# A change to a kernel

A Trainium2 kernel in Tile. Each change is traced through the code before it is run; then its result is given, and at the end why.

## The inputs

From the reference program:

~~~python
D_MODEL = 1024
BATCH = 1
SEQ = 512
DEPTH = 1
PLE_DIM = 256
EPS = 1e-6
SSD_HEADDIM = 64
SSD_INNER = D_MODEL
SSD_HEADS = SSD_INNER // SSD_HEADDIM
SSD_GROUPS = 2
SSD_STATE = 128
SSD_CONV = 4
SSD_CHUNK = 128
SSD_CONV_CH = SSD_INNER + 2 * SSD_GROUPS * SSD_STATE
CONF_CH = D_MODEL
CONF_KERNEL = 31
OFF_XBC = SSD_INNER
OFF_DT = OFF_XBC + SSD_CONV_CH
OFF_GLU = OFF_DT + SSD_HEADS
OFF_GATE = OFF_GLU + 2 * CONF_CH
N_IN = OFF_GATE + 2 * D_MODEL
N_GROUPS = 4
EXPERTS_PER_GROUP = 8
N_EXPERTS = N_GROUPS * EXPERTS_PER_GROUP
TOP_K = 2
D_EXPERT = 512
MOE_BLOCK = 256
kernel_name = 'hybrid_ssd_conformer_hmoe_block'
~~~

The reference program's inputs, by name, type and shape:

~~~text
x: float32 [1, 512, 1024]
p: float32 [1, 1, 512, 256]
norm_mix_g: float32 [1, 1024]
w_in: float32 [1, 1024, 6672]
ssd_conv_w: float32 [1, 4, 1536]
ssd_conv_b: float32 [1, 1536]
ssd_dt_bias: float32 [1, 16]
ssd_a_log: float32 [1, 16]
ssd_d: float32 [1, 16]
ssd_norm_g: float32 [1, 1024]
w_ssd_out: float32 [1, 1024, 1024]
conf_dw_w: float32 [1, 31, 1024]
conf_dw_b: float32 [1, 1024]
conf_ln_g: float32 [1, 1024]
conf_ln_b: float32 [1, 1024]
w_conf_out: float32 [1, 1024, 1024]
w_o: float32 [1, 1024, 1024]
norm_ffn_g: float32 [1, 1024]
router_group_w: float32 [1, 1024, 4]
router_group_b: float32 [1, 4]
router_expert_w: float32 [1, 1024, 32]
router_expert_b: float32 [1, 32]
expert_w_gate: float32 [1, 32, 1024, 512]
expert_w_up: float32 [1, 32, 1024, 512]
expert_w_down: float32 [1, 32, 512, 1024]
norm_ple_g: float32 [1, 1024]
w_ple_gate: float32 [1, 1024, 1024]
w_ple_proj: float32 [1, 256, 1024]
final_norm_g: float32 [1024]
~~~

## The kernel

This version passes the check below. Parts that the changes do not touch are left out, as marked.

~~~python
from collections import defaultdict
from contextlib import ExitStack
import concourse.bass as bass
import concourse.tile as tile
from concourse import mybir
from concourse._compat import with_exitstack
F32 = mybir.dt.float32
F32R = mybir.dt.float32r
BF = mybir.dt.bfloat16
I32 = mybir.dt.int32
AF = mybir.ActivationFunctionType
OP = mybir.AluOpType
AX = mybir.AxisListType
D = 1024
T = 512
NT = T // 128
KD = D // 128
# ... lines 18 to 24 left out
OFF_GLU = OFF_DT + NH
OFF_GATE = OFF_GLU + 2 * D
NEXP = 32
NGRP = 4
PER = 8
DE = 512
SL = 64
EG = 4
PLE = 256
CK = 31
_CH = {}
_o = 0
for _n, _w in (("mix", 8), ("c4w", 48), ("c4b", 12), ("ssdg", 8), ("dww", 8 * CK), ("dwb", 8),
# ... lines 38 to 45 left out
for _g in PLAN:
    _q = []
    for _i, _t in enumerate(_g):
        _b = len(CAP)
        if _t == "s":
            if _q[-1][-1][3] == SL // 2 and _q[-1][-1][2] == 0:
                _q[-1].append((_b, 0, SL // 2, SL // 2))
            else:
                _q.append([(_b, 0, 0, SL // 2)])
            CAP.append(SL // 2)
        else:
            _q.extend([(_b, SL * _m, 0, SL)] for _m in range(int(_t)))
            CAP.append(SL * int(_t))
    GROUPS.append(_q)
assert len(CAP) == NEXP and all(len(_q) == EG for _q in GROUPS)
RANK = [0] * NEXP
# ... lines 62 to 67 stand in the diff
    _CST[_n] = (_o, _w)
    _o += _w
NCST = _o
class Parts:
    def __init__(self, tiles, n):
        self.tiles = tiles
        self.n = n
# ... lines 75 to 84 stand in the diff
    def st(shape, dt, tag, bufs=1):
        return sb.tile(shape, dt, name=tag, tag=tag, bufs=bufs)
    def acc():
        return ps.tile([128, 512], F32, name="acc", tag="acc", bufs=6)
    def acc2():
# ... lines 90 to 95 stand in the diff
        o = _CH[n][0]
        return chv[:, o + i:o + i + w]
    rwv = st([128, rowv.shape[1]], F32, "rowv")
    nc.gpsimd.dma_start(rwv, rowv.to_broadcast([128, rowv.shape[1]]))
    ident = st([128, 128], F32, "ident")
    nc.gpsimd.memset(ident, 0.0)
    nc.gpsimd.affine_select(out=ident, in_=ident, compare_op=OP.not_equal, fill=1.0, base=0,
                            pattern=[[-1, 128]], channel_multiplier=1)
    tri = st([128, 128], F32, "tri")
    nc.gpsimd.memset(tri, 1.0)
    nc.gpsimd.affine_select(out=tri, in_=tri, compare_op=OP.is_ge, fill=0.0, base=0,
                            pattern=[[1, 128]], channel_multiplier=-1)
    ones = st([128, 128], F32, "ones")
    nc.gpsimd.memset(ones, 1.0)
    epst = st([128, 1], F32, "epst")
    nc.gpsimd.memset(epst, EPS)
    identr = st([128, 128], F32R, "identr")
    nc.vector.tensor_copy(identr, ident)
    negm = st([128, 128], F32, "k2", 4)
    nc.gpsimd.memset(negm, 0.0)
    nc.gpsimd.affine_select(out=negm, in_=negm, compare_op=OP.is_ge, fill=-1e30, base=0,
# ... lines 117 to 119 left out
    def junk():
        return st([128, D], BF, "k2", 4)
    def rstd_of(ss, n, w):
        r = st([128, w], F32, "rst", 4)
        nc.scalar.activation(r, ss, AF.Sqrt, bias=epst, scale=1.0 / n)
        nc.vector.reciprocal(r, r)
        return r
    def split_t(dsth, dstl, src, g):
        if g is not None:
            nc.scalar.activation(dsth, src, AF.Copy, scale=g)
            nc.vector.scalar_tensor_tensor(dstl, src, g, dsth, op0=OP.mult, op1=OP.subtract)
        else:
            nc.scalar.copy(dsth, src)
            nc.vector.tensor_sub(dstl, src, dsth)
# ... lines 134 to 139 stand in the diff
    state = {"n": 0, "load": 0, "split": 0, "lo": 0, "credit": 0, "top": 0}
    room = {"raw": 4, "H": 0}
    def load(src, pool="raw"):
        loads.append(dict(src=src, pool=pool, users=0))
        return loads[-1]
    def unit(ld, mms, cut=None, cost=0.0):
        if ld is not None:
            if not isinstance(ld, dict):
                ld = load(ld)
            ld["users"] += 1
        units.append(dict(ld=ld, mms=mms, cut=cut, cost=cost))
        return len(units) - 1
    def job(n, f, *a):
        jobs[n].append((f, a))
    tasks = []
    PACE = 1.46
    def task(early, late, cost, f, *a):
        tasks.append((early, late, cost, f, a))
    def pump():
        while state["load"] < len(loads):
            ld = loads[state["load"]]
# ... lines 161 to 164 left out
            t = st([128] + list(src.shape[1:]), F32, ld["pool"], 4 if ld["pool"] == "raw" else 6)
            nc.sync.dma_start(t, src)
            ld["t"] = t
            state["load"] += 1
    def pair_of(n, shape):
        if n >= NB and (n - NB) % 5 in (1, 3):
            t = st([128, 2] + shape[1:], F32R, "H", 6)
            return t[:, 0], t[:, 1]
        return st(shape, F32R, "wh", 3), st(shape, F32R, "wl", 3)
    def split_hi():
        n = state["split"]
        if n >= len(units):
            return
        state["split"] += 1
        u = units[n]
        ld = u["ld"]
        if ld is None:
# ... lines 182 to 184 left out
        u["raw"] = ld["t"] if u["cut"] is None else u["cut"](ld["t"])
        u["wh"], u["wl"] = pair_of(n, list(u["raw"].shape))
        nc.scalar.copy(u["wh"], u["raw"])
    def split_lo():
        n = state["lo"]
        if n >= len(units):
            return
        state["lo"] += 1
        u = units[n]
        ld = u["ld"]
        if ld is None:
            return
        nc.vector.tensor_sub(u["wl"], u["raw"], u["wh"])
        ld["users"] -= 1
        if ld["users"] == 0:
            room[ld["pool"]] += 1
    def split():
        split_hi()
        split_lo()
    def after(cost):
        n = state["n"]
# ... lines 206 to 211 stand in the diff
            t = min((t for t in tasks if t[0] <= n), key=lambda t: t[1], default=None)
            if t is None or (state["credit"] <= 0 and t[1] > n):
                break
            tasks.remove(t)
            state["credit"] -= t[2]
            t[3](*t[4])
    def step():
        n = state["n"]
        top = state["top"]
        if n < NB:
            while state["split"] <= min(n + 2, top):
                split()
        else:
            while state["split"] <= min(n + 4, top):
                split_hi()
            while state["lo"] <= min(n + 3, top):
                split_lo()
        pump()
        u = units[n]
        if u["mms"] is not None:
            u["mms"](u["wh"], u["wl"])
        after(u["cost"])
    def idle():
        after(0.0)
    def run(upto=None):
        while state["n"] < (len(units) if upto is None else upto):
            step()
    def block(w, r0, nr, c0, ncol):
        return lambda: w[r0:r0 + nr, c0:c0 + ncol].rearrange("(k p) n -> p k n", p=128)
    P = {}
    def proj(key, w, c0, ah, alo):
        def mms(wh, wl):
            pt = acc()
            P[key] = pt
            for k in range(KD):
                mm(pt, wh[:, k, :], ah[al, k, al], k == 0, False)
                mm(pt, wh[:, k, :], alo[al, k, al], False, False)
                mm(pt, wl[:, k, :], ah[al, k, al], False, k == KD - 1)
        return unit(block(w, 0, D, c0, 128), mms)
    def tokproj(key, w, ah, alo, n, done=None):
        first = None
        for kb in range(4):
            def mms(wh, wl, kb=kb):
                if kb == 0:
                    P[key, n] = [acc() for _ in range(NT)]
                for c in range(NT):
                    cs = slice(c * 128, (c + 1) * 128)
                    for kk in range(2):
                        k = 2 * kb + kk
                        o = P[key, n][c]
                        mm(o, ah[al, k, cs], wh[:, kk, :], k == 0, False)
                        mm(o, ah[al, k, cs], wl[:, kk, :], False, False)
                        mm(o, alo[al, k, cs], wh[:, kk, :], False, k == KD - 1)
                    if kb == 3 and done is not None:
                        done(c)
            i = unit(block(w, kb * 256, 256, n * 512, 512), mms)
            first = i if first is None else first
        return first
    xl = Parts(halves(F32, (128, 2, D)), 2)
    xn = Parts(halves(F32, (128, 2, D)), 2)
    ss = st([128, NT], F32, "ss", 2)
    for c in range(NT):
        nc.sync.dma_start(xl[al, c, al], x[c * 128:(c + 1) * 128, :])
        nc.scalar.activation(junk(), xl[al, c, al], AF.Square, accum_out=ss[:, c:c + 1])
    r0 = rstd_of(ss, D, NT)
    for c in range(NT):
        nc.vector.tensor_scalar(xn[al, c, al], xl[al, c, al], r0[:, c:c + 1], None, op0=OP.mult)
    uh = st([128, KD, T], F32R, "uh")
    ul = st([128, KD, T], F32R, "ul")
    def u_tile(k):
        pt = acc()
        for c in range(NT):
            nc.tensor.transpose(pt[:, c * 128:(c + 1) * 128], xn[al, c, slice(k * 128, (k + 1) * 128)], ident)
        split_t(uh[:, k, :], ul[:, k, :], pt, ch("mix", k))
    cj = [None] * KD
    queues = []
    def fill(n):
        for i in range(n):
            if not queues:
                return
            q = queues[1 if i % 3 == 1 and len(queues) > 1 else 0]
# ... lines 293 to 316 stand in the diff
            def tap(i):
# ... lines 318 to 329 stand in the diff
    xs = []
    bt = st([128, 2, T], F32, "bt")
    ct = st([128, 2, T], F32, "ct")
    btok = st([128, NT, 2, 128], F32, "btok")
# ... lines 334 to 348 stand in the diff
            if not xs:
                xs.extend(halves(F32))
# ... lines 351 to 366 stand in the diff
    nc.scalar.copy(dtp[:, :, 0, :], dtw)
    nc.vector.tensor_sub(dtp[:, :, 1, :], dtw, dtp[:, :, 0, :])
    S = {}
    W = [128, NT, 16]
    def sm(n, b=1):
        return st(W, F32, n, b)
    def dt0():
        pt = acc()
        for k in range(KD):
            w = dtp[:, k].rearrange("p a n -> p (a n)")
            mm(pt[:32], w, uh[:, k, :], k == 0, False)
            mm(pt[:32], w, ul[:, k, :], False, k == KD - 1)
        dh = st([32, T], F32, "hm")
        nc.scalar.copy(dh, pt[:32])
# ... lines 381 to 383 left out
    def dt1():
        p2 = acc()
        for c in range(NT):
            mm(p2[:, c * 16:(c + 1) * 16], S["dh"][:, c * 128:(c + 1) * 128], S["sel2"], True, True)
        raw = sm("et")
        nc.vector.tensor_add(raw, p2[:, :64].rearrange("p (c n) -> p c n", n=16), rwv[:, None, 0:16].to_broadcast(W))
        e = sm("dtx", 4)
        nc.scalar.activation(e, raw, AF.Abs)
        nc.scalar.activation(e, e, AF.Exp, scale=-1.0)
# ... lines 393 to 395 left out
    def dt2():
# ... lines 397 to 402 left out
        s2 = sm("dtx", 4)
        nc.vector.tensor_mul(s2, s, s)
        a = sm("nac")
        nc.vector.tensor_scalar(a, s2, 1.0 / 17, 1.0 / 15, op0=OP.mult, op1=OP.add)
# ... lines 407 to 432 left out
    def dt4():
# ... lines 434 to 446 left out
        nc.scalar.copy(hm[0:16], ph[:16])
# ... lines 448 to 454 left out
    C = [dict() for _ in range(NT)]
    def ssd_cb(c):
        cs = slice(c * 128, (c + 1) * 128)
        pcb = acc()
        for g in range(2):
            mm(pcb[:, g * 128:(g + 1) * 128], bt[:, g, cs], ct[:, g, cs], True, True)
        cb = st([128, 2, 128], F32, "cb", 2)
        nc.scalar.copy(cb, pcb[:, :256].rearrange("p (g n) -> p g n", n=128))
        C[c]["cb"] = cb
    def ssd_decay(c, q):
        cs = slice(c * 128, (c + 1) * 128)
        pg = acc()
        mm(pg, identr, negr[:, None, :].to_broadcast([128, 4, 128]), True, False)
        for i in range(4):
            hh = 4 * q + i
            mm(pg[:, i * 128:(i + 1) * 128], S["sl"][:, hh:hh + 1].to_broadcast([48, 128]), S["hm"][:, cs],
               False, i == 3)
        m = st([128, 4, 128], F32, "m", 2)
        for i in range(4):
            hh = 4 * q + i
            nc.scalar.activation(m[:, i, :], pg[:, i * 128:(i + 1) * 128], AF.Exp, bias=S["nac"][:, c, hh:hh + 1])
        C[c]["m", q] = m
    def ssd_mix(c, q):
        m = C[c]["m", q]
        for i in range(4):
            hh = 4 * q + i
            nc.vector.scalar_tensor_tensor(m[:, i, :], m[:, i, :], S["dt"][:, c, hh:hh + 1], C[c]["cb"][:, hh // 8, :],
                                           op0=OP.mult, op1=OP.mult)
    def ssd_diag(c, q):
        if q == 0:
            C[c]["py"] = acc2()
        for i in range(4):
            hh = 4 * q + i
            mm(C[c]["py"][:, hh * 64:(hh + 1) * 64], C[c]["m", q][:, i, :],
               xs[hh // 8][:, c, (hh % 8) * 64:(hh % 8 + 1) * 64], True, True)
    def ssd_skip(c):
        y = st([128, D], F32, "k4", 2)
        for g in range(2):
            gs = slice(g * 512, (g + 1) * 512)
            nc.vector.tensor_tensor(r3(y[:, gs]), r3(xs[g][:, c, :]),
                                    rwv[:, 32 + 8 * g:40 + 8 * g, None].to_broadcast(B8), op=OP.mult)
        C[c]["y"] = y
    def ssd_sum(c):
# ... lines 498 to 512 stand in the diff
            nc.scalar.activation(xw[:, i * HD:(i + 1) * HD], xs[g][:, c, i * HD:(i + 1) * HD], AF.Copy,
                                 scale=S["wd"][:, c, 8 * g + i:8 * g + i + 1])
# ... lines 515 to 521 stand in the diff
        else:
            nw = prev[g]
            nc.vector.tensor_tensor(r3(nw), r3(nw), S["cd"][:, c, g * 8:(g + 1) * 8, None].to_broadcast(B8), op=OP.mult)
            nc.vector.tensor_add(nw, nw, pst)
# ... lines 526 to 533 stand in the diff
    def ssd_norm(c, k2):
        if not yhl:
            yhl["h"] = Parts(halves(F32R), 4)
            yhl["l"] = Parts(halves(F32R), 4)
        y = C[c]["y"]
        cs = slice(c * 128, (c + 1) * 128)
        pt = acc()
        for kk in range(4):
            k = 4 * k2 + kk
            nc.tensor.transpose(pt[:, kk * 128:(kk + 1) * 128], y[:, k * 128:(k + 1) * 128], ident)
# ... lines 544 to 560 stand in the diff
        def __getitem__(self, i):
            return yhl[self.key][i]
# ... lines 563 to 620 stand in the diff
        pm = acc()
        mm(pm, ones, ln["sum"], True, True)
        ln["pm"] = pm
    def ln1(j):
# ... lines 625 to 656 stand in the diff
            mx["h"] = st([128, KD, T], F32R, "uh")
# ... lines 658 to 684 stand in the diff
        def __getitem__(self, i):
            return mx[self.key][i]
    hh_ = {}
    def load_h():
        h = st([128, NT, D], F32, "Z")
        for c in range(NT):
            nc.sync.dma_start(h[:, c, :], x[c * 128:(c + 1) * 128, :])
        hh_["h"] = h
    NO = len(units)
    tokproj("o2", w_o, Mix("h"), Mix("l"), 0)
    tokproj("o2", w_o, Mix("h"), Mix("l"), 1, lambda c: rout_tok(c))
    job(NO, load_h)
    NB = len(units)
    def add_h(c, n):
        hv = hh_["h"][:, c, n * 512:(n + 1) * 512]
        nc.vector.tensor_add(hv, hv, P["o2", n][c])
    R = {}
    def rout_load():
        gf = st([128, D], F32, "bt")
        nc.gpsimd.dma_start(gf, rows[0:1, :].to_broadcast([128, D]))
        rws = st([128, KD, 36], F32, "glu", 3)
        nc.gpsimd.dma_start(rws, rw.rearrange("(k p) n -> p k n", p=128))
        R.update(gf=gf, rws=rws)
    def rout_scale():
        rws = R["rws"]
        nc.vector.tensor_tensor(rws, rws, ch("ffng", 0, KD)[:, :, None].to_broadcast([128, KD, 36]), op=OP.mult)
        R["ss"] = st([128, NT, 2], F32, "ss", 2)
        R["pl"] = acc2()
    def rout_sq(c, n):
        hv = hh_["h"][:, c, n * 512:(n + 1) * 512]
        j = st([128, 512], BF, "k2", 4)
        nc.scalar.activation(j, hv, AF.Square, accum_out=R["ss"][:, c, n:n + 1])
    def rout_tr(c, n):
        hv = hh_["h"][:, c, n * 512:(n + 1) * 512]
        pt = acc()
        for k in range(4):
            nc.tensor.transpose(pt[:, k * 128:(k + 1) * 128], hv[:, k * 128:(k + 1) * 128], ident)
        t = st([128, 4, 128], F32, "k2", 4)
        nc.scalar.copy(t, pt.rearrange("p (k n) -> p k n", n=128))
# ... lines 724 to 729 left out
    def rout_g(c, n):
        ns = slice(n * 512, (n + 1) * 512)
# ... lines 732 to 778 left out
    job(NO + 6, table, AF.Sqrt)
    G = {}
# ... lines 781 to 788 left out
    job(NB - 1, free, -4, "raw")
# ... lines 790 to 792 left out
    PY = {}
    UN = {}
    BLK = {(gi, j): q for gi, g in enumerate(GROUPS) for j, q in enumerate(g)}
    PARTS = [[(gj, i) for gj, q in BLK.items() for i, m in enumerate(q) if m[0] == b] for b in range(NEXP)]
# ... lines 797 to 800 left out
    def gu_unit(b, ld, i, q):
        def mms(wh, wl):
            for gj, h_ in PARTS[b]:
                r = BLK[gj][h_][3]
                if q == 0:
                    PG[gj, h_, i] = acc()
                o = PG[gj, h_, i][:2 * r]
                for kk in range(2):
                    k = 2 * q + kk
                    a = stat(XT[gj[0]][k][:, gj[1]], h_, r)
                    mm(o, a, wh[:, kk, :], k == 0, False)
                    mm(o, a, wl[:, kk, :], False, k == KD - 1)
        return unit(ld, mms, lambda t: t[:, 2 * (q % 2):2 * (q % 2) + 2, :], 0.86 * len(PARTS[b]))
    def d_unit(b, ld, f):
        def mms(wh, wl):
            for i, (gj, h_) in enumerate(PARTS[b]):
                nh = len(BLK[gj])
                if f == 0 and h_ == 0:
                    if i == 0 and b < NEXP - 1:
                        p2 = acc2()
                        PY[gj] = [p2[:, :512], p2[:, 512:]]
                    else:
                        PY[gj] = [acc(), acc()]
                for n in range(2):
                    mm(PY[gj][n], HS[gj][h_][:, f, :], wh[:, 0, n * 512:(n + 1) * 512], f == 0 and h_ == 0, False)
                    mm(PY[gj][n], HS[gj][h_][:, f, :], wl[:, 0, n * 512:(n + 1) * 512], False,
                       f == 3 and h_ == nh - 1)
        return unit(ld, mms, lambda t: t[:, f % 2:f % 2 + 1, :], 0.86 * len(PARTS[b]))
    def evict(gj, h_):
        r = BLK[gj][h_][3]
        if h_ == 0:
            UN[gj] = [st([128, DE], F32, "k2", 4) for _ in range(2)]
        for i in range(2):
            nc.scalar.copy(UN[gj][i][h_ * 2 * r:(h_ + 1) * 2 * r], PG.pop((gj, h_, i))[:2 * r])
    def hid_tr(gj):
        pt = acc()
        for i, v in enumerate(UN[gj]):
# ... lines 838 to 840 left out
        job(state["n"], hid_act, gj)
    def hid_act(gj):
        pt = UN.pop(gj)
        t = st([128, 4, SL], F32, "k2", 4)
        nc.scalar.activation(t, pt[:, :256].rearrange("p (f s) -> p f s", s=SL), AF.Silu)
        UN[gj] = t, pt
        job(state["n"] + 1, hid_mul, gj)
    def hid_mul(gj):
        t, pt = UN.pop(gj)
        nc.vector.tensor_mul(t, t, pt[:, 256:].rearrange("p (f s) -> p f s", s=SL))
        UN[gj] = t
        job(state["n"] + 1, hid_hi, gj)
    def hid_hi(gj):
        t = UN[gj]
        HS[gj] = []
        for b, _, c0, r in BLK[gj]:
            hs = st([128, 4, 128], F32R, "m", 2)
            if r < SL:
                o = SL // 2 - c0
                nc.gpsimd.tensor_copy(hs.rearrange("p f (a s) -> p f a s", s=SL)[:, :, :, o:o + r],
                                      CS["zero"][:, :, None, None].to_broadcast([128, 4, 2, r]))
            nc.scalar.copy(hs[:, :, c0:c0 + r], t[:, :, c0:c0 + r])
            HS[gj].append(hs)
        job(state["n"] + 1, hid_lo, gj)
    def hid_lo(gj):
        t = UN.pop(gj)
        for hs, (b, _, c0, r) in zip(HS[gj], BLK[gj]):
# ... lines 868 to 872 left out
        for b, s0, c0, r in BLK[gi, j]:
# ... lines 874 to 879 left out
        pt = acc()
# ... lines 881 to 905 left out
    def y_lo(gj, n):
# ... lines 907 to 909 left out
        ns = slice(n * 512, (n + 1) * 512)
        nc.scalar.copy(G["tb", gj][half, ns], PY[gj][n][64:])
    def y_sum(gj, n):
# ... lines 913 to 916 left out
        ns = slice(n * 512, (n + 1) * 512)
        nc.vector.tensor_add(G["s2", gi, j // 2][half, ns], PY[gj][n][:64], G["tb", gj][half, ns])
    def pair_hi(gi, q, n):
        s2 = G["s2", gi, q]
# ... lines 921 to 925 left out
        ns = slice(n * 512, (n + 1) * 512)
        nc.scalar.activation(a[:, ns], s2[:, ns], AF.Copy, scale=gt)
    def pair_lo(gi, q, n):
        s2 = G["s2", gi, q]
        gt = G["gt", gi, q]
        a, b = G["y", gi, q]
        ns = slice(n * 512, (n + 1) * 512)
# ... lines 933 to 950 left out
        pt = acc()
# ... lines 952 to 957 left out
    def p_unit(ld, n):
        def mms(wh, wl):
            for c in range(NT):
                pt = acc()
                cs = slice(c * 128, (c + 1) * 128)
                for k in range(2):
                    mm(pt, pj["h"][:, k, cs], wh[:, k, :], k == 0, False)
                    mm(pt, pj["h"][:, k, cs], wl[:, k, :], False, False)
                    mm(pt, pj["l"][:, k, cs], wh[:, k, :], False, k == 1)
                pj["o", c, n] = st([128, T], F32, "cj", 9)
                nc.scalar.copy(pj["o", c, n], pt)
# ... lines 969 to 980 left out
        for i, (gj, h_) in enumerate(PARTS[b]):
# ... lines 982 to 1003 left out
    for b in range(NEXP):
# ... lines 1005 to 1007 left out
        first = len(units)
# ... lines 1009 to 1021 left out
        for i, (gj, h_) in enumerate(PARTS[b]):
# ... lines 1023 to 1031 left out
        gj, h_ = PARTS[b][-1]
# ... lines 1033 to 1041 left out
    E = {}
# ... lines 1043 to 1045 left out
        nc.scalar.activation(j, hv, AF.Square, accum_out=E["ss"][:, c, n:n + 1])
# ... lines 1047 to 1056 left out
        pt = acc()
# ... lines 1058 to 1060 left out
    def e_mm(n, c, k, wh, wl):
        cs = slice(c * 128, (c + 1) * 128)
# ... lines 1063 to 1066 left out
    def e_gate(c, n):
        ns = slice(n * 512, (n + 1) * 512)
        sg = st([128, T], F32, "k2", 4)
# ... lines 1070 to 1081 left out
    def e_out(c, r):
        w = r.shape[1]
        for i in range(w):
            o = st([128, D], F32, "k4", 2)
            b = c - w + 1 + i
            for n in range(2):
                ns = slice(n * 512, (n + 1) * 512)
# ... lines 1089 to 1093 left out
    def e_unit(ld, n, kb):
        def mms(wh, wl):
            if n == 0:
                if kb == 0:
                    P["pg", 0] = [acc() for _ in range(NT)]
                for c in range(NT):
                    for kk in range(2):
                        e_mm(0, c, 2 * kb + kk, wh[:, kk, :], wl[:, kk, :])
                return
            E["w", kb] = wh, wl
            if kb < 3:
                return
            P["pg", 1] = [None] * NT
            for c in range(NT):
                P["pg", 1][c] = acc()
                for k in range(KD):
                    wh, wl = E["w", k // 2]
                    e_mm(1, c, k, wh[:, k % 2, :], wl[:, k % 2, :])
                if c > 1:
                    e_end(range(0 if c == 2 else c - 1, c))
                e_gate(c, 1)
            e_end([NT - 1])
# ... lines 1116 to 1119 left out
        for kb in range(4):
# ... lines 1121 to 1146 left out
    rs = rstd_of(ssum, D, NT)
    def u2(n, c):
        ns = slice(n * 512, (n + 1) * 512)
# ... lines 1150 to 1170 left out
    gm, gs = argmax1(gl, NGRP)
# ... lines 1172 to 1213 left out
    def order1():
# ... lines 1215 to 1221 left out
        key = small([N2, 1])
        nc.vector.tensor_reduce(key, vs, axis=AX.X, op=OP.add)
# ... lines 1224 to 1257 left out
        pt = acc()
# ... lines 1259 to 1301 left out
    with tc.For_i(0, n_ext):
# ... lines 1303 to 1329 left out
        nc.vector.scalar_tensor_tensor(base, base, float(SL), ef, op0=OP.mult, op1=OP.add)
# ... lines 1331 to 1356 left out
        oht = st([SL, T], F32R, "glu", 3)
        nc.scalar.copy(oht, po[:SL])
# ... lines 1359 to 1364 left out
        def piece(w, shape, r0):
            t = st(shape, F32, "k4", 2)
            nc.sync.dma_start(t, kp(w[bass.ds(ereg, 1)].rearrange("o a n -> (o a) n"))[:, r0:r0 + shape[1], :])
            a = st(shape, F32R, "wh", 3)
            nc.scalar.copy(a, t)
            b = st(shape, F32R, "wl", 3)
# ... lines 1371 to 1373 left out
        for w in (eg, eu):
            o = acc()
            for q in range(4):
                wh, wl = piece(w, [128, 2, DE], 2 * q)
                for kk in range(2):
                    k = 2 * q + kk
                    a = stat(xt[:, k], 0, SL)
                    mm(o, a, wh[:, kk, :], k == 0, False)
                    mm(o, a, wl[:, kk, :], False, k == KD - 1)
            t = st([128, DE], F32, "k2", 4)
            nc.scalar.copy(t, o)
            gu.append(t)
        pt = acc()
        for i, v in enumerate(gu):
            for f in range(4):
                mm(pt[:, i * 256 + f * 64:i * 256 + (f + 1) * 64], v[:, f * 128:(f + 1) * 128], cs_("i2"), True, True)
        hd = st([128, 4, SL], F32, "k2", 4)
        nc.scalar.activation(hd, pt[:, :256].rearrange("p (f s) -> p f s", s=SL), AF.Silu)
        nc.vector.tensor_mul(hd, hd, pt[:, 256:].rearrange("p (f s) -> p f s", s=SL))
        hs = st([128, 4, 128], F32R, "m", 2)
        nc.scalar.copy(hs[:, :, :SL], hd)
        nc.vector.tensor_sub(hs[:, :, SL:], hd, hs[:, :, :SL])
        py = acc2()
        for f in range(4):
            wh, wl = piece(ed, [128, 1, D], f)
            for n in range(2):
                ns = slice(n * 512, (n + 1) * 512)
                mm(py[:, ns], hs[:, f, :], wh[:, 0, ns], f == 0, False)
                mm(py[:, ns], hs[:, f, :], wl[:, 0, ns], False, f == 3)
        tb = st([SL, D], F32, "bt")
        nc.scalar.copy(tb, py[SL:])
        s2 = st([SL, D], F32, "k4", 2)
        nc.vector.tensor_add(s2, py[:SL], tb)
        ya = st([SL, D], F32R, "ct")
        nc.scalar.activation(ya, s2, AF.Copy, scale=gt)
        yb = st([SL, D], F32R, "btok")
        nc.vector.scalar_tensor_tensor(yb, s2, gt, ya, op0=OP.mult, op1=OP.subtract)
        for c in range(NT):
            for n in range(2):
                po = acc()
                for i, y in enumerate((ya, yb)):
                    mm(po, oht[:, c * 128:(c + 1) * 128], y[:, n * 512:(n + 1) * 512], i == 0, i == 1)
                hv = h[:, c, n * 512:(n + 1) * 512]
                nc.vector.tensor_add(hv, hv, po)
        nc.vector.tensor_scalar(icnt, icnt, 1.0, None, op0=OP.add)
    banks.remove(bank)
# ... lines 1420 to 1424 left out
    E["gf"] = st([128, D], F32, "bt")
    nc.gpsimd.dma_start(E["gf"], rows[1:2, :].to_broadcast([128, D]))
    for k in range(4):
        e_tr(k)
        if k < 3:
            split()
    for k in range(4, KD):
# ... lines 1432 to 1436 left out
    state["top"] = len(units) - 1
    run()
_INS = ["x", "p", "chan", "rowv", "rows", "cst", "w_in", "w_ssd_out", "w_conf_out", "w_o", "rw", "eg", "eu", "ed",
        "w_ple_gate", "w_ple_proj"]
def layout(i):
    import numpy as np
    def cols(v, w):
        v = np.asarray(v)
        return v.reshape(-1, 128, *v.shape[1:]).swapaxes(0, 1).reshape(128, w)
# ... lines 1446 to 1448 left out
    parts = [("mix", i["norm_mix_g"][0]), ("c4w", np.asarray(i["ssd_conv_w"])[0].T), ("c4b", i["ssd_conv_b"][0]),
# ... lines 1450 to 1479 left out
def kernel(**inputs):
# ... lines 1481 to 1484 left out
    args = [nc.dram_tensor(n, arrays[n].shape, mybir.dt.from_np(arrays[n].dtype), kind="ExternalInput").ap()
            for n in _INS]
    args.append(nc.dram_tensor("out", (T, D), F32, kind="ExternalOutput").ap())
# ... lines 1488 to 1491 left out
~~~

## The check

Each version is built for the chip and then run in the instruction-level simulator with its race detector on. The run must end, and the outputs must be finite and agree with the reference within bounds. A version can fail by a data race, a semaphore race, a deadlock, NaN or inf, wrong values, a read of memory that it has not written, or a refusal by the build. The simulator fills memory that was never written with NaN and refuses most reads of bytes that still belong to an earlier tile. Tile gives a tile its slot at its first write; tiles of one tag take their slots in the order in which the code first writes them, while other ready work may be reordered; a deadlock over slots is found when the kernel is built.

## Change 1, to the kernel above

~~~diff
--- before.py
+++ after.py
@@ -62,6 +62,7 @@
 for _i, _b in enumerate(sorted(range(NEXP), key=lambda b: (b >= NFIX, -CAP[b], b))):
     RANK[_b] = _i
 _CST = {}
+SEQ = "g0 u4 g1 g2 u5 g3 g4 g5 u6 g6 g7 o0 o1 o2 u7 o3 o4 o5 o6 o7 c0 c1 c2 c3 ln c4 c5 c6 c7"
 _o = 0
 for _n, _w in (("slot", 2 * SL), ("desc", PER), ("sel", NEXP), ("rank", 2 * NEXP), ("addv", NEXP),
                ("eid", 1), ("cap", NEXP), ("cap0", NEXP), ("i2", SL)):
@@ -75,10 +76,35 @@
     def __getitem__(self, i):
         t = self.tiles[i[1] // self.n]
         return t[i[0], i[2]] if self.n == 1 else t[i[0], i[1] % self.n, i[2]]
+class Timed:
+    def __init__(self, eng, clock, cost):
+        self.eng = eng
+        self.clock = clock
+        self.cost = cost
+    def __getattr__(self, name):
+        f = getattr(self.eng, name)
+        def call(*a, **k):
+            o = k["out"] if "out" in k else a[0] if a else None
+            if o is not None and hasattr(o, "shape"):
+                n = 1
+                for v in o.shape[1:]:
+                    n *= v
+                self.clock[0] += self.cost(n, a)
+            return f(*a, **k)
+        return call
+class Core:
+    def __init__(self, nc):
+        self.nc = nc
+        self.pe = [0.0]
+        self.dve = [0.0]
+        self.vector = Timed(nc.vector, self.dve, lambda n, a: n / 960 + 0.08)
+        self.tensor = Timed(nc.tensor, self.pe, lambda n, a: max(0.107, n / 2370))
+    def __getattr__(self, name):
+        return getattr(self.nc, name)
 @with_exitstack
 def tile_hybrid(ctx: ExitStack, tc: tile.TileContext, x, p, chan, rowv, rows, cst, w_in, w_ssd, w_conf, w_o,
                 rw, eg, eu, ed, w_pg, w_pp, out, dbg=None):
-    nc = tc.nc
+    nc = Core(tc.nc)
     sb = ctx.enter_context(tc.tile_pool(name="sb", bufs=1))
     ps = ctx.enter_context(tc.tile_pool(name="ps", bufs=1, space=bass.MemoryType.PSUM))
     ctx.enter_context(tc.manual_schedule())
@@ -90,6 +116,8 @@
         return ps.tile([128, D], F32, name="acc2", tag="acc2", bufs=1)
     def mm(o, a, b, start, stop):
         nc.tensor.matmul(o, a, b, start=start, stop=stop)
+        if b.dtype == F32:
+            nc.pe[0] += max(0.1, 3 * o.shape[-1] / 2370)
     chv = st([128, NCHAN], F32, "chan")
     nc.gpsimd.dma_start(chv, chan)
     def ch(n, i, w=1):
@@ -134,6 +162,8 @@
     def halves(dt, shape=(128, 4, T)):
         return [st(list(shape), dt, "H", 6) for _ in range(2)]
     al = slice(None)
+    LAG = 4.0
+    LEAD = 0.0
     units = []
     loads = []
     jobs = defaultdict(list)
@@ -206,6 +236,7 @@
         while jobs.get(n):
             f, a = jobs[n].pop(0)
             f(*a)
+        balance()
         state["n"] = n + 1
         state["credit"] = min(state["credit"] + PACE - cost, PACE)
         while True:
@@ -293,24 +324,40 @@
             q.pop(0)()
             if not q:
                 queues.remove(q)
+    def balance():
+        nc.dve[0] = max(nc.dve[0], nc.pe[0] - LAG)
+        i = 0
+        while queues and nc.dve[0] < nc.pe[0] + LEAD:
+            q = queues[1 if i % 3 == 1 and len(queues) > 1 else 0]
+            q.pop(0)()
+            if not q:
+                queues.remove(q)
+            i += 1
     ln = {}
+    live = [0]
+    def room_glu():
+        while live[0] >= 3 and queues:
+            fill(1)
+        live[0] += 1
     def glu(j):
         nb = proj(("b", j), w_in, OFF_GLU + D + 128 * j, uh, ul)
         na = proj(("a", j), w_in, OFF_GLU + 128 * j, uh, ul)
         loc = {}
         def sig():
-            sg = st([128, T], F32, "k2", 4)
-            nc.scalar.activation(sg, P.pop(("b", j)), AF.Sigmoid)
-            loc["sg"] = sg
-        def mul():
-            while len(queues) >= 3:
-                fill(1)
             g = st([128, CK - 1 + T], F32, "glu", 3)
             nc.gpsimd.memset(g[:, :CK - 1], 0.0)
-            nc.vector.tensor_mul(g[:, CK - 1:], P.pop(("a", j)), loc["sg"])
+            nc.scalar.activation(g[:, CK - 1:], P.pop(("b", j)), AF.Sigmoid)
             loc["g"] = g
+        def mul():
+            g = loc["g"]
+            nc.vector.tensor_mul(g[:, CK - 1:], P.pop(("a", j)), g[:, CK - 1:])
             def first():
-                c = st([128, T], F32, "cj", 9)
+                if j < 4:
+                    c = st([128, T], F32, "cj", 9)
+                else:
+                    if cj[4] is None:
+                        cj[4:] = [late[:, i, :] for late in [st([128, 4, T], F32, "H", 6)] for i in range(4)]
+                    c = cj[j]
                 nc.scalar.activation(c, g[:, CK - 1:], AF.Identity, bias=ch("dwb", j),
                                      scale=ch("dww", CK * j + CK - 1))
                 cj[j] = c
@@ -318,12 +365,16 @@
                 c = cj[j]
                 nc.vector.scalar_tensor_tensor(c, g[:, i:i + T], ch("dww", CK * j + i), c, op0=OP.mult, op1=OP.add)
                 if i == CK - 2:
+                    live[0] -= 1
                     if "sum" not in ln:
                         ln["sum"] = st([128, T], F32, "cj", 9)
                         nc.vector.tensor_copy(ln["sum"], c)
                     else:
                         nc.vector.tensor_add(ln["sum"], ln["sum"], c)
-            queues.append([first] + [lambda i=i: tap(i) for i in range(CK - 1)])
+            n = state["n"] if j < 4 else max(state["n"], XD)
+            job(n + 1, first)
+            job(n + 2, queues.append, [lambda i=i: tap(i) for i in range(CK - 1)])
+        job(nb + 1, room_glu)
         job(nb + 1, sig)
         job(na + 1, mul)
         return nb
@@ -334,15 +385,20 @@
     def xbc(j):
         n = proj(("x", j), w_in, OFF_XBC + 128 * j, uh, ul)
         loc = {}
+        def head():
+            a = st([128, T], F32, "k2", 4)
+            nc.scalar.activation(a, P["x", j], AF.Identity, bias=ch("c4b", j), scale=ch("c4w", 4 * j + 3))
+            loc["a"] = a
         def conv():
             pt = P.pop(("x", j))
-            a = st([128, T], F32, "k2", 4)
-            nc.scalar.activation(a, pt, AF.Identity, bias=ch("c4b", j), scale=ch("c4w", 4 * j + 3))
+            a = loc["a"]
             for i in range(3):
                 s = 3 - i
                 nc.vector.scalar_tensor_tensor(a[:, s:], pt[:, :T - s], ch("c4w", 4 * j + i), a[:, s:],
                                                op0=OP.mult, op1=OP.add)
                 fill(1)
+        def silu():
+            a = loc["a"]
             loc["d"] = a if j < 8 else bt[:, j - 8, :] if j < 10 else ct[:, j - 10, :]
             nc.scalar.activation(loc["d"], a, AF.Silu)
         def trans():
@@ -351,16 +407,38 @@
             tp = acc()
             for c in range(NT):
                 nc.tensor.transpose(tp[:, c * 128:(c + 1) * 128], loc["d"][:, c * 128:(c + 1) * 128], ident)
+            loc["t"] = tp
+        def out_():
             o = xs[j // 4][:, :, (j % 4) * 128:(j % 4 + 1) * 128] if j < 8 else btok[:, :, j - 8, :]
-            nc.scalar.copy(o, tp.rearrange("p (c n) -> p c n", n=128))
+            nc.scalar.copy(o, loc["t"].rearrange("p (c n) -> p c n", n=128))
+        job(n + 1, head)
         job(n + 1, conv)
+        job(n + 2, silu)
         if j < 10:
             job(n + 3, trans)
+            job(n + 3, out_)
         return n
     z = st([128, NT, D], F32, "Z")
-    def z_epi(n):
-        for c in range(NT):
-            nc.scalar.activation(z[:, c, n * 512:(n + 1) * 512], P["z", n][c], AF.Silu)
+    def z_quarter(i):
+        pt = [None, None]
+        def mms(kb, wh, wl):
+            if kb == 0:
+                pt[:] = [acc(), acc()]
+            for c in range(NT):
+                cs = slice(c * 128, (c + 1) * 128)
+                o = pt[c // 2][:, (c % 2) * 256:(c % 2 + 1) * 256]
+                for kk in range(4):
+                    k = 4 * kb + kk
+                    mm(o, uh[al, k, cs], wh[:, kk, :], k == 0 and c % 2 == 0, False)
+                    mm(o, uh[al, k, cs], wl[:, kk, :], False, False)
+                    mm(o, ul[al, k, cs], wh[:, kk, :], False, k == KD - 1 and c % 2 == 1)
+        def epi(b):
+            nc.scalar.activation(z[:, 2 * b:2 * b + 2, i * 256:(i + 1) * 256],
+                                 pt[b].rearrange("p (c n) -> p c n", n=256), AF.Silu)
+        for kb in range(2):
+            n = unit(block(w_in, kb * 512, 512, i * 256, 256), lambda wh, wl, kb=kb: mms(kb, wh, wl))
+        for b in range(2):
+            job(n + 1, epi, b)
     dtw = st([128, KD, 16], F32, "k2", 4)
     nc.gpsimd.dma_start(dtw, w_in[:, OFF_DT:OFF_DT + 16].rearrange("(k p) n -> p k n", p=128))
     dtp = st([128, KD, 2, 16], F32R, "m", 2)
@@ -498,15 +576,16 @@
         nc.vector.tensor_add(C[c]["y"], C[c]["y"], C[c]["py"])
     def ssd_off(c, g):
         cs = slice(c * 128, (c + 1) * 128)
-        gs = slice(g * 512, (g + 1) * 512)
-        y = C[c]["y"]
         po = acc()
         mm(po, ct[:, g, cs], prev[g], True, True)
         t = st([128, T], F32, "k2", 4)
         for i in range(8):
             nc.scalar.activation(t[:, i * HD:(i + 1) * HD], po[:, i * HD:(i + 1) * HD], AF.Copy,
                                  scale=S["et"][:, c, 8 * g + i:8 * g + i + 1])
-        nc.vector.tensor_add(y[:, gs], y[:, gs], t)
+        C[c]["off", g] = t
+    def ssd_add(c, g):
+        gs = slice(g * 512, (g + 1) * 512)
+        nc.vector.tensor_add(C[c]["y"][:, gs], C[c]["y"][:, gs], C[c].pop(("off", g)))
     def ssd_state(c, g):
         xw = st([128, T], F32, "k2", 4)
         for i in range(8):
@@ -515,7 +594,7 @@
         C[c]["xw", g] = xw
     def ssd_carry(c, g):
         pst = acc()
-        mm(pst, btok[:, c, g, :], C[c]["xw", g], True, True)
+        mm(pst, btok[:, c, g, :], C[c].pop(("xw", g)), True, True)
         if c == 0:
             prev[g] = st([128, T], F32, f"prev{g}")
             nc.scalar.copy(prev[g], pst)
@@ -526,8 +605,9 @@
     def ssd_gate(c):
         y = C[c]["y"]
         nc.vector.tensor_mul(y, y, z[:, c, :])
+    def ssd_sq(c):
         s1 = st([128, 1], F32, "ss1", 2)
-        nc.scalar.activation(junk(), y, AF.Square, accum_out=s1)
+        nc.scalar.activation(junk(), C[c]["y"], AF.Square, accum_out=s1)
         C[c]["r"] = rstd_of(s1, INNER, 1)
     def ssd_scale(c):
         nc.scalar.activation(C[c]["y"], C[c]["y"], AF.Copy, scale=C[c]["r"])
@@ -544,17 +624,13 @@
         for kk in range(4):
             k = 4 * k2 + kk
             split_t(yhl["h"][al, k, cs], yhl["l"][al, k, cs], pt[:, kk * 128:(kk + 1) * 128], ch("ssdg", k))
-    FI = 4
     for j in range(4):
         n = glu(j)
-        job(n, fill, FI)
-        job(n + 1, fill, FI)
         for i in range(3):
-            n = xbc((3 * j + i + 8) % 12)
-            job(n, fill, FI - 2)
+            xbc((3 * j + i + 8) % 12)
         if j == 1:
             for i, f in ((0, dt0), (1, dt1), (3, dt2), (6, dt3), (7, dt4)):
-                job(n + 1 + i, f)
+                job(n + 3 + i, f)
     class Late:
         def __init__(self, key):
             self.key = key
@@ -563,58 +639,69 @@
     def chunk(c, n):
         job(n, ssd_cb, c)
         for q in range(4):
+            if q >= 2:
+                job(n + q, ssd_diag, c, q - 2)
             job(n + q, ssd_decay, c, q)
-            job(n + q, fill, 4)
-            job(n + q, ssd_mix, c, q)
-            job(n + q + 1, ssd_diag, c, q)
+            if q >= 1:
+                job(n + q, ssd_mix, c, q - 1)
+        job(n + 4, ssd_diag, c, 2)
+        job(n + 4, ssd_mix, c, 3)
         job(n + 4, ssd_skip, c)
-        job(n + 4, ssd_sum, c)
+        job(n + 5, ssd_diag, c, 3)
         for g in range(2):
             if c > 0:
-                job(n + 5 + g, ssd_off, c, g)
+                job(n + 4 + g, ssd_off, c, g)
+                job(n + 5 + g, ssd_add, c, g)
             if c < NT - 1:
-                job(n + 5 + g, ssd_state, c, g)
-                job(n + 6 + g, ssd_carry, c, g)
+                job(n + 4 + g, ssd_state, c, g)
+                job(n + 5 + g, ssd_carry, c, g)
+        job(n + 6, ssd_sum, c)
+        b = max(n + 7, f0 + 9)
+        for i, f in enumerate((ssd_gate, ssd_sq, ssd_scale)):
+            job(b + i // 2, f, c)
+        job(b + 2, ssd_norm, c, 0)
+        job(b + 3, ssd_norm, c, 1)
     f0 = len(units)
-    tokproj("z", w_in, uh, ul, 0)
-    tokproj("z", w_in, uh, ul, 1)
-    for n in range(2):
-        job(f0 + 4 * n + 3, z_epi, n)
-    for j in range(4, 8):
-        glu(j)
-    NG = len(units)
+    XD = f0 + 17
     for c in range(NT):
         chunk(c, f0 + 4 * c)
-        b = f0 + max(4 * c + 7, 9)
-        job(b, ssd_gate, c)
-        job(b + 1, ssd_scale, c)
-        job(b + 2, ssd_norm, c, 0)
-        job(b + 3, ssd_norm, c, 1)
+    for i in range(4):
+        z_quarter(i)
     def free(n, pool="H"):
         room[pool] += n
-    m1 = {}
+    m1 = []
     def gate_sig1(j):
-        if not m1:
-            m1["p"] = Parts(halves(F32), 4)
-        nc.scalar.activation(m1["p"][al, j, al], P.pop(("g", j)), AF.Sigmoid)
+        if j < 4:
+            m1.append(st([128, T], F32, "cj", 9))
+        elif j == 4:
+            t = st([128, 4, T], F32, "H", 6)
+            m1.extend(t[:, i, :] for i in range(4))
+        nc.scalar.activation(m1[j], P.pop(("g", j)), AF.Sigmoid)
     def gate_mul(j):
-        nc.vector.tensor_mul(m1["p"][al, j, al], P.pop(("o", j)), m1["p"][al, j, al])
-    gseq = [("g", j) for j in range(7)]
-    for j in range(KD):
-        gseq.append(("o", j))
-        if j + 7 < KD:
-            gseq.append(("g", j + 7))
-    for kind, j in gseq:
-        if kind == "g":
-            n = proj(("g", j), w_in, OFF_GATE + 128 * j, uh, ul)
-            job(n + 1, gate_sig1, j)
+        nc.vector.tensor_mul(m1[j], P.pop(("o", j)), m1[j])
+    gc = {}
+    def gate_sig2(j):
+        if not gc:
+            gc["t"] = st([128, KD, T], F32, "Z")
+        nc.scalar.activation(gc["t"][:, j, :], P.pop(("g2", j)), AF.Sigmoid)
+    def gate_conv(j):
+        n = proj(("g2", j), w_in, OFF_GATE + D + 128 * j, uh, ul)
+        job(n + 1, gate_sig2, j)
+    def gate_ssd(j):
+        n = proj(("g", j), w_in, OFF_GATE + 128 * j, uh, ul)
+        job(n + 1, gate_sig1, j)
+    def ssd_out(j):
+        n = proj(("o", j), w_ssd, 128 * j, Late("h"), Late("l"))
+        job(n + 1, gate_mul, j)
+        if j == KD - 1:
+            job(n, free, 1)
+    KIND = {"g": gate_ssd, "c": gate_conv, "u": glu, "o": ssd_out}
+    NLN = None
+    for w in SEQ.split():
+        if w == "ln":
+            NLN = len(units)
         else:
-            n = proj(("o", j), w_ssd, 128 * j, Late("h"), Late("l"))
-            job(n + 1, gate_mul, j)
-            if j == KD - 1:
-                job(n, free, 2)
-        job(n, fill, 6)
-    NL = len(units)
+            KIND[w[0]](int(w[1]))
     def ln0():
         while queues:
             fill(2)
@@ -625,32 +712,31 @@
         nc.vector.scalar_tensor_tensor(cj[j], ln["pm"], -1.0 / D, cj[j], op0=OP.mult, op1=OP.add)
         t = ln["sum"] if j == 0 else st([128, T], F32, "k2", 4)
         nc.scalar.activation(t, cj[j], AF.Square)
-        if j:
-            nc.vector.tensor_add(ln["sum"], ln["sum"], t)
+        ln["sq", j] = t
+    def ln_add(j):
+        if j == 0:
+            ln["pv"] = acc()
+        mm(ln["pv"], ones, ln.pop(("sq", j)), j == 0, j == KD - 1)
     def ln2():
-        pv = acc()
-        mm(pv, ones, ln["sum"], True, True)
         rs = st([128, T], F32, "hm")
-        nc.scalar.activation(rs, pv, AF.Sqrt, bias=epst, scale=1.0 / D)
+        nc.scalar.activation(rs, ln["pv"], AF.Sqrt, bias=epst, scale=1.0 / D)
         nc.vector.reciprocal(rs, rs)
         ln["rs"] = rs
     cm = {}
     def ln3(j):
         if j == 0:
             cm["h"] = Parts(halves(F32R), 4)
-            cm["l"] = Parts([], 1)
+            cm["l"] = []
         t = st([128, T], F32, "k2", 4)
         nc.vector.tensor_mul(t, cj[j], ln["rs"])
         nc.scalar.activation(t, t, AF.Silu, bias=ch("lnb", j), scale=ch("lng", j))
         nc.scalar.copy(cm["h"][al, j, al], t)
-        lo = st([128, T], F32R, "cj", 9)
-        nc.vector.tensor_sub(lo, t, cm["h"][al, j, al])
-        cm["l"].tiles.append(lo)
-    class Conf:
-        def __init__(self, key):
-            self.key = key
-        def __getitem__(self, i):
-            return cm[self.key][i]
+        if j < 4:
+            cm["l"].append(st([128, T], F32R, "cj", 9))
+        elif j == 4:
+            lo = st([128, 4, T], F32R, "H", 6)
+            cm["l"].extend(lo[:, i, :] for i in range(4))
+        nc.vector.tensor_sub(cm["l"][j], t, cm["h"][al, j, al])
     mx = {}
     def mix_out(j):
         if not mx:
@@ -658,27 +744,41 @@
             mx["l"] = st([128, KD, T], F32R, "ul")
         sg = gc["t"][:, j, :]
         nc.vector.tensor_mul(sg, P.pop(("c", j)), sg)
-        nc.vector.tensor_add(sg, sg, m1["p"][al, j, al])
+        nc.vector.tensor_add(sg, sg, m1[j])
         split_t(mx["h"][al, j, al], mx["l"][al, j, al], sg, None)
-    gc = {}
-    def gate_sig2(j):
-        if not gc:
-            gc["t"] = st([128, KD, T], F32, "Z")
-        nc.scalar.activation(gc["t"][:, j, :], P.pop(("g", j)), AF.Sigmoid)
+    job(NLN, ln0)
     for j in range(KD):
-        n = proj(("g", j), w_in, OFF_GATE + D + 128 * j, uh, ul)
-        job(n + 1, gate_sig2, j)
-    job(NL, ln0)
+        job(NLN + 1 + j // 4, ln1, j)
+        job(NLN + 2 + j // 4, ln_add, j)
+    job(NLN + 3, ln2)
     for j in range(KD):
-        job(NL + 1 + j // 4, ln1, j)
-    job(NL + 3, ln2)
-    for j in range(KD):
-        job(NL + 4 + j // 2, ln3, j)
-    for j in range(KD):
-        n = proj(("c", j), w_conf, 128 * j, Conf("h"), Conf("l"))
-        job(n + 1, mix_out, j)
-        if j == KD - 1:
-            job(n + 1, free, 2)
+        job(NLN + 3 + j // 2, ln3, j)
+    def conv_out(n):
+        pt = []
+        def mms(kb, wh, wl):
+            if kb == 0:
+                if n == 0:
+                    p2 = acc2()
+                    pt.extend([p2[:, :512], p2[:, 512:]])
+                while len(pt) < 4:
+                    pt.append(acc())
+            for kk in range(2):
+                k = 2 * kb + kk
+                for j in range(4):
+                    js = slice(j * 128, (j + 1) * 128)
+                    mm(pt[j], wh[:, kk, js], cm["h"][al, k, al], k == 0, False)
+                    mm(pt[j], wh[:, kk, js], cm["l"][k], False, False)
+                    mm(pt[j], wl[:, kk, js], cm["h"][al, k, al], False, k == KD - 1)
+            if kb == 3:
+                for j in range(4):
+                    P["c", 4 * n + j] = pt[j]
+        for kb in range(4):
+            i = unit(block(w_conf, kb * 256, 256, n * 512, 512), lambda wh, wl, kb=kb: mms(kb, wh, wl))
+        for j in range(4):
+            job(i + j // 2, mix_out, 4 * n + j)
+        return i
+    conv_out(0)
+    job(conv_out(1), free, 3)
     class Mix:
         def __init__(self, key):
             self.key = key
~~~

### Trace

1. Hunks in order.
   - `SEQ` fixes a unit order after the z units.
   - `Timed` and `Core` wrap engines and count time; `mm` adds to `nc.pe[0]`.
   - `LAG`, `LEAD` and `balance()` drain conv taps from `queues` by the modelled clocks.
   - `glu`: sigmoid goes straight into tag `glu` (3 slots); `room_glu`; late accumulators `cj[4:]` in one `H` tile.
   - `xbc`: split into head, conv, silu, trans, out_ (`k2`, `acc`).
   - `z_quarter` replaces the z `tokproj`: 2 banks, 2 token blocks per bank.
   - `ssd_off`/`ssd_add`, `ssd_carry`, `ssd_sq`: split; `k2` tiles are held over one unit.
   - `chunk` is re-timed and now holds the gate/scale/norm jobs. `dt*` jobs move from n+1 to n+3.
   - `m1` becomes four `cj` tiles and one `H` tile; the order of g, c, u, o comes from `SEQ`.
   - The layer norm sums squares on PE; `cm["l"]` is four `cj` tiles and one `H` tile.
   - `conv_out` replaces the w_conf projections; `free` counts change from 2+2 to 1+3.

2. `z_quarter` accumulation. The flag is `k == 0 and c % 2 == 0`. For bank 0, c=0 k=0 clears the bank's bits and writes columns 0–255. c=1 k=0 has no start and lands on 256–511, whose bits are clear, so it overwrites; this is the Trainium skill's PSUM idiom of `first_mm` only on the first matmul issued in that bank. The stop falls at c=1, k=7, the bank's last block. Raw shape is [128, 4, 256], 4 KiB, as [128, 2, 512] was. Sound.

3. Does any `acc` step need a seventh slot? At a quarter's first unit, 2 old tiles (epi at n+1) and 2 new ones live, plus one short-lived tile per chunk job: 5. At the first unit of `conv_out(1)`: P["c",2] and P["c",3] remain, plus 4: 6. At the first o2 unit: 2 left plus 4: 6. It fits.

4. `m` tag, 2 slots. At n+2 the order is diag(0), decay(2), mix(1), so m0 is read before m2 takes its slot. At n+4 diag(c,2) is registered before chunk c+1's decay(0); at n+5 diag(c,3) precedes decay(c+1,1). `acc2`: `ssd_sum(c)` at n+6 is registered before `ssd_diag(c+1, 0)` at the same index. Both close on registration order.

5. `dt4` runs at n+10, where n is the last xbc unit of j=1. Ten units follow n before f0, so f0 = n+11; `S` is complete at f0-1, and decay first reads it at f0. xs: xbc 7 is unit f0-1, its `out_` runs at f0+2, and xs[1] is first read at f0+4. Closed.

6. `glu` slots: `room_glu` for j=6 runs at f0+19. Blocks 4 and 5 are not yet queued there, but a third live block would be j=3, whose taps are in `queues`, so draining reaches 2. For j=7 at f0+26 the queues hold 6 and what is left of 4 and 5. No stall.

7. `H`, 6 slots. `gate_sig1(4)` is at f0+17 and follows `ssd_diag(3,3)`, the last xs reader. From there: yhl 4, m1 1, late cj 1 = 6. After o7: cj, m1, one load, cm.h 2, cm.l 1 = 6. At `free` 3 the cm tiles are already read. Fits.

8. Who writes `yhl` before the `ssd_out` units read it? For c=3, `chunk(c, f0 + 4 * c)` gives n = f0+12, so `b = max(n + 7, f0 + 9)` = f0+19. `ssd_norm(3, 0)` is at b+2 = f0+21 and `ssd_norm(3, 1)` at b+3 = f0+22. The latter writes k = 4..7, tokens 384–511.

9. Position of o0. The z quarters take f0..f0+7 (4 × 2 units). Then g0 8; u4 9,10; g1 11; g2 12; u5 13,14; g3 15; g4 16; g5 17; u6 18,19; g6 20; g7 21; o0 22. `glu` makes two `proj` calls and each `proj` makes one unit. So o0 is unit f0+22.

10. Which comes first within step f0+22? `step()` runs `u["mms"](u["wh"], u["wl"])` and only then `after(u["cost"])`, which holds `while jobs.get(n)`. So o0's matmuls are issued before `ssd_norm(3, 1)`. They read `ah[al, k, al]` for every k and all 512 tokens, through `Late("h")`, which resolves to `yhl` at call time.

11. Could those bytes have been written earlier? Chunks 0, 1 and 2 write only their own `cs`; the k2=1 call of chunk 3 is the only writer of tokens 384–511 at k 4..7. Before the change, z (8), glu 4–7 (8) and g0–g6 (7) put o0 at f0+23, one step after the norm. `SEQ` puts 8 gates and 3 glu pairs in front, 14 units instead of 15, and moves glu 7 after o2. The margin of one is gone. Tile orders accesses by code order, so the later write simply waits for this read. The `H` slot held other tiles earlier, so the region is unwritten for this tile.

12. Remaining places. `cm` against `conv_out(0)`: ln3 pairs run at NLN+3..NLN+6 and kb units at NLN+4..NLN+7, each one step later; closed. ln squares in `k2`: at most 4 live. `cj`: four cj, four m1 and one more = 9. `Z`: z is last read at f0+19, `gc["t"]` starts after f0+32, and `load_h` is registered after the last `mix_out`. `y` in `k4`: skip(2) at f0+12 follows norm(0,1) of the same step by registration.

13. Weighing. No slot cycle or illegal operand shows in the printed lines, so the build should complete. The certain fault on every schedule is o0's matmul reading yhl high and low parts, k 4..7, tokens 384–511, before their only write. Forecast: the simulator refuses it as a read of unwritten or foreign bytes.

Verdict before the run: it reads memory that it has not written, or goes out of bounds (chance of passing: 4 in 100).

### Result

The version read memory that it had not written, or went out of bounds.

~~~text
RuntimeError: Attempt to read data for sbuf tensor H_2075 (id: 210) accessed memory that's potentially conflicting with
  - H_90 (line 112, id: 17)
~~~

## Trying a fix

Steps 8 to 11 found this fault: o0 at f0+22 reads ahead of `ssd_norm(3, 1)`. `H_2075` fits the `yhl` tile being read; the other line's `H_90`, line 112, id 17, is likely an early `xl` or `xn` half still owning the unwritten bytes.

~~~diff
--- before.py
+++ after.py
@@ -661,5 +661,5 @@
             job(b + i // 2, f, c)
         job(b + 2, ssd_norm, c, 0)
-        job(b + 3, ssd_norm, c, 1)
+        job(b + 2, ssd_norm, c, 1)
     f0 = len(units)
     XD = f0 + 17
~~~

Both halves of chunk 3's norm now run at f0+21, after the scale at f0+20 and one step before o0 at f0+22, so every `yhl` byte is written first. No unit moves, so the slot counts for `H`, `k4` and `glu` stand. The new load is a second short-lived `acc` tile in a norm's step, which its own splits release. A later fault hidden by this stop remains the main risk. Chance of passing: 87 in 100.

The patched version passed the check.

The pass confirms that chunk 3's `yhl` writes now precede o0's read, which cures the fault; the patched version was not run on a chip. It does not confirm which early tile the message's second line names. What is given up is the one-unit spacing between a chunk's two norm jobs, in all four chunks. Putting u7 back ahead of o0 in `SEQ` is another place, untested here.

## Why change 1 failed

The rule comes from code order: Tile orders accesses as the code issues them, so a read issued before its producer gets no wait for it. The original kernel was protected only by its unit count, 15 units between z and o0, which left one step after the norm. On a chip the matmul would take leftover bytes, since Tile adds no wait for data that is issued later. That is harm, not just a checker's objection.

The trace in hindsight. Steps 8 to 11 decided it, and their indices hold on a recount.

Step 5 is false in its premise. The diff drops the assignment `n = xbc(...)`, so in `job(n + 3 + i, f)` the `n` is what `n = glu(j)` returned, the first unit of glu 1 and not the last xbc unit. Fourteen units follow it before f0, so f0 = n+15 and `dt4` runs at n+10 = f0-5. Its conclusion, that `S` is complete before f0, still holds.

Step 1 is wrong in one item: the diff does not split `ssd_carry`, it only makes it take its `xw` tile with `pop`.

The pass of the patched version shows that no slot count stops the build or the run, though it does not prove each count in steps 3, 4, 6 and 7 by itself. No second fault showed.

To carry over. When a change reorders hand-scheduled units, recompute the index of the first consumer against the job index of the last producer. Note that here a unit's matmuls are issued before the jobs of the same index, so an equal index is already too late.
